# A change to a kernel

A Trainium2 kernel in raw Bass. Each change is traced through the code before it is run; then its result is given, and at the end why.

## The inputs

From the reference program:

~~~python
D_MODEL = 1024
BATCH = 1
SEQ = 512
DEPTH = 2
HEAD_DIM = 64
N_Q_HEADS = 8
N_KV_HEADS = 2
GQA_GROUP = N_Q_HEADS // N_KV_HEADS
WINDOW = 128
ROPE_THETA = 10000.0
RET_HEADS = 4
RET_QK_DIM = 128
RET_V_DIM = 2 * RET_QK_DIM
RET_CHUNK = 128
RET_THETA = 10000.0
D_FF = 4 * D_MODEL
EPS = 1e-6
ATT_Q = N_Q_HEADS * HEAD_DIM
ATT_KV = N_KV_HEADS * HEAD_DIM
RET_QK = RET_HEADS * RET_QK_DIM
RET_V = RET_HEADS * RET_V_DIM
SPLIT_SIZES = (ATT_Q, ATT_KV, ATT_KV, RET_QK, RET_QK, RET_V, RET_V, D_MODEL, D_MODEL)
W_IN = sum(SPLIT_SIZES)
SPLIT_POINTS = tuple(int(v) for v in np.cumsum(SPLIT_SIZES)[:-1])
CHUNK = 64
Q_BLOCK = 128
ATT_HEADS = 8
ATT_HEAD_DIM = 64
IDX_HEADS = 8
IDX_DIM = 64
TOPK_MAX = 256
ROPE_THETA_2 = 500000.0
ROPE_FRACTION_DIV = 4
GLA_HEADS = 4
GLA_DK = 128
GLA_DV = 256
GLA_GATE_RANK = 16
GLA_TAU = 16.0
D_FF_2 = 2816
CONV_WIDTH = 3
LN_EPS = 1e-5
DN_ALPHA = (2.0 * DEPTH) ** 0.25
DN_BETA = (8.0 * DEPTH) ** -0.25
IDXQ_WIDTH = IDX_HEADS * IDX_DIM
def setup_inputs(seed=0):
    out = dict(first_inputs(seed))
    for name, value in second_inputs(seed + 1).items():
        if name != "x":
            out[name + "_2"] = value
    return out
def setup_inputs(seed=0):
    import zlib
    import numpy as np
    out = dict(_drawn_inputs(seed))
    spreads = {}
    factors = {'sinks': 6.766,
     'gla_b_gate_2': 4.4,
     'gla_norm_g_2': 8.0,
     'b_mix_out_2': 2.699,
     'conv_b_2': 6.002}
    for name, (base, spread) in spreads.items():
        noise = np.random.default_rng([zlib.crc32(name.encode()), seed]).standard_normal(out[name].shape)
        drawn = base * np.exp(spread * noise) if base else spread * noise
        out[name] = __import__('jax').numpy.asarray(drawn.astype(out[name].dtype))
    for name, factor in factors.items():
        out[name] = (out[name] * factor).astype(out[name].dtype)
    return out
~~~

## The kernel

This version passes the check below. Parts that the changes do not touch are left out, as marked.

~~~python
from contextlib import ExitStack
import numpy as np
import concourse.bass as bass
from concourse import mybir
F32 = mybir.dt.float32
F32R = mybir.dt.float32r
I32 = mybir.dt.int32
ALU = mybir.AluOpType
ACT = mybir.ActivationFunctionType
AX = mybir.AxisListType.X
P = 128
D = 1024
S = 512
# ... lines 14 to 16 left out
EPS = 1e-6
# ... lines 18 to 21 left out
HD = 64
WINDOW = 128
RET_HEADS, RET_QK, RET_V = 4, 128, 256
# ... lines 25 to 27 left out
GLA_HEADS, GLA_DK, GLA_DV, GLA_RANK, GLA_TAU = 4, 128, 256, 16, 16.0
# ... lines 29 to 40 left out
def _stream(i):
# ... lines 42 to 59 left out
    for l in range(DEPTH):
        w = i["w_in_2"][l]
        aq, ak, av, iq, ik, iw, gq, gk, gv, glr, gr, ga, gb = np.split(
# ... lines 63 to 84 left out
VB = dict(gla_g=0, b_mix=8, ln1_g=16, ln1_b=24, ln2_g=32, ln2_b=40, conv_b=48, conv_w=92, g_final=224)
# ... lines 86 to 109 left out
def _constants():
# ... lines 111 to 115 left out
    half = HD // 2
# ... lines 117 to 150 left out
    def after(self, *names, own=True):
        need = {}
        for name in names:
            if name is None or (name not in self.marks and not self.marks.get("complete")):
                continue
            who, n = self.marks[name]
            need[who] = max(need.get(who, 0), n)
        if own:
            need[self.name] = self.n
        for who, n in need.items():
            if n > 0:
                self.eng.wait_ge(self.sems[who], n)
    def done(self, instruction, *name):
        instruction.then_inc(self.sem, 1)
        self.n += 1
        if name:
            self.marks[name if len(name) > 1 else name[0]] = (self.name, self.n)
def program(nc, stream, x_in, consts_in, rot_in, vec_in, wgate_in, pos_in, out, marks):
    ctx = ExitStack()
    with ctx:
# ... lines 171 to 174 left out
        X = sb("x", [P, KD, S])
# ... lines 176 to 181 left out
        AR = sb("arena", [P, 28, S])
        TMP = sb("tmp", [P, 4, S])
        CT = sb("ct", [P, CW])
        ROT = sb("rotary", [P, 2, S])
        VEC = sb("vec", [P, 2, VW])
        ST = sb("stats", [P, 108])
        WG = sb("w_gate", [32, S])
        PS = ctx.enter_context(nc.psum_tensor("ps", [P, 8, S], F32))
# ... lines 190 to 194 left out
        sems = dict(pe=sem("pe_done"), act=sem("act_done"), dve=sem("dve_done"), const=const_loaded,
                    down_full=down_full, down_added=down_added, x0=x_loaded[0], x1=x_loaded[1], x2=x_loaded[2],
                    x3=x_loaded[3])
# ... lines 198 to 212 left out
        def _(sp):
            for c in range(4):
                k = slice(2 * c, 2 * c + 2)
# ... lines 216 to 235 left out
        def at_a(l):
            n = NPA * l
            return dict(q=n, kv=n + 1, rq=n + 3, rk=n + 5, ga=n + 7, wa=n + 11, rv=n + 13, gb=n + 21, wb=n + 25,
                        wo=n + 29, ff=n + 33)
        def at_b(l):
            n = DEPTH * NPA + NPB * l
            return dict(q=n, k=n + 2, iq=n + 4, misc=n + 6, v=n + 7, ga=n + 9, gq=n + 13, wa=n + 15, gk=n + 17,
                        gv=n + 19, gb=n + 27, wb=n + 31, wo=n + 35, ff=n + 39)
# ... lines 244 to 264 left out
        def pairs_b(l):
            out = []
            for i in range(16):
                b, j = i // 4, i % 4
                out.append(dict(nk=(b + 1) * P, q=AR[:, j, b * P:(b + 1) * P], k=AR[:, 4 + j, 0:(b + 1) * P],
                                v=lambda kb, j=j: AR[:, 14 + kb, 2 * j * 64:(2 * j + 2) * 64],
                                mask=mask_b(b), weight=-NEG, sink=None,
                                ready=[("b", l, "mask", b)] + [("read", "b", l, "av", p, m) for p in range(2) for m in range(2)],
                                o=AR[:, 8 + j, b * P:(b + 1) * P]))
            return out
        def probs(i, nk):
            return TMP[:, 2 * (i % 2):2 * (i % 2) + 2, 0:nk]
# ... lines 277 to 281 left out
                next(work, None)
        def next_rot(l, t):
            return {("a", DEPTH - 1): 0}.get((t, l), l + 1 if t == "b" and l + 1 < DEPTH else None)
        def rg_unit(h, e):
            return AR[:, (6 + 4 * e if h % 2 else e), :]
        def bank_of(*name):
            return PS[:, marks.get(("bank",) + name, 0), :]
        def up_panel(ff, g, per):
            return ff if isinstance(g, int) and g == 0 else ff + 2 + per * (g - 1)
        def down_panel(ff, g, per, groups):
            if isinstance(g, int) and g == groups - 1:
                return ff + 2 + per * (groups - 1)
            return ff + 4 + per * g
        @block.tensor
        def _(pe):
# ... lines 297 to 306 left out
            def split_products(ps, k, last, wh, wl, xh, xl):
                pe.matmul(ps, wh, xh, start=(k == 0), stop=False)
                pe.matmul(ps, wh, xl, start=False, stop=False)
                return pe.matmul(ps, wl, xh, start=False, stop=last)
            def gemm_tiles(n, kt, ms, xh, xl, ready, name):
                s = n % 2
                pe.wait_ge(lo_ready, n + 3)
                for m in range(ms):
# ... lines 315 to 323 left out
                    bank_reader[b] = ("read",) + name(m)
# ... lines 325 to 330 left out
            def gemm_first(n, kt, ms, xh, xl, ready, name):
# ... lines 332 to 336 left out
                for k in range(kt):
                    T.after(ready(k), own=False)
                    for m in range(ms):
# ... lines 340 to 342 left out
                        if k == kt - 1:
                            T.done(mm, *name(m))
                            bank_reader[banks[m]] = ("read",) + name(m)
# ... lines 346 to 349 left out
            def tok_tiles(n, ready, name):
                s = n % 2
                pe.wait_ge(lo_ready, n + 3)
                for t in range(NB):
# ... lines 354 to 356 left out
                    for k in range(KD):
                        if t == 0:
                            T.after(ready(k), own=False)
                        ps = PS[:, b, (t % 2) * 256:(t % 2) * 256 + 256]
                        xh, xl = XH[:, k, t * P:(t + 1) * P], XL[:, k, t * P:(t + 1) * P]
                        wh, wl = WH[:, s, k * 256:(k + 1) * 256], WL[:, s, k * 256:(k + 1) * 256]
                        pe.matmul(ps, xh, wh, start=(k == 0), stop=False)
# ... lines 364 to 374 left out
            def column_sums(src, kt, bank, ready, after, name):
                T.after(*after, own=False)
                for k in range(kt):
                    T.after(ready(k), own=False)
                    mm = pe.matmul(PS[:, bank, :], CT[:, 128:256], src(k), start=(k == 0), stop=(k == kt - 1))
                    T.done(mm, *name, k)
                marks[name] = marks[name + (kt - 1,)]
# ... lines 382 to 521 left out
            for l in range(DEPTH):
# ... lines 523 to 528 left out
                def swap_a(j):
                    swapped(AR[:, j, :], CT[:, 256:384], 4 + j % 2,
                            [("read", t, l, "q", j), (t, l, "n1_scaled", KD - 1) if j < 2 else (t, l) + before[j]],
                            (t, l, "swap", j))
                gemm_first(w["q"], KD, 2, XH, XL, h_ready, lambda m: (t, l, "q", m))
                gemm(w["kv"], KD, 2, XH, XL, h_ready, lambda m: (t, l, "q", 4 + m))
# ... lines 535 to 539 left out
                T.after(("read", t, l, "q", 5), bank_reader[6], own=False)
# ... lines 541 to 555 left out
                def retention_swaps():
                    for j in range(8):
                        swapped(AR[:, 6 + j, :], CT[:, 384:512], 3,
                                [("read", t, l, "rqk", j), (t, l, "roped", 4 + j) if j else bank_reader[3]],
# ... lines 560 to 569 left out
                def fillers():
                    for h in range(RET_HEADS):
                        yield from gemm_tiles(w["rv"] + 2 * h + 1, KD, 2, XH, XL, h_ready, lambda m: (t, l, "rg", h, m))
                        if h + 1 < RET_HEADS:
# ... lines 574 to 580 stand in the diff
                    q, k, v = AR[:, 6 + h, :], AR[:, 10 + h, :], AR[:, 14 + 2 * (h % 2):16 + 2 * (h % 2), :].rearrange("p a (b e) -> p (a b) e", b=2)
                    run(fill)
                    T.after((t, l, "r_out_read", h - 1) if h else (t, l, "s_read", 15), own=False)
                    for c in range(NB):
# ... lines 585 to 593 left out
                    T.after((t, l, "kz", h), ("read", t, l, "rv", h, 0), ("read", t, l, "rv", h, 1),
                            (t, l, "state", h - 1, 3) if h else (t, l, "pt_read", 15), own=False)
                    for c in range(NB - 1):
                        mm = pe.matmul(PS[:, 6 + c // 2, (c % 2) * 256:(c % 2) * 256 + 256], TMP[:, 1, c * P:(c + 1) * P],
                                       v[:, c, :], start=True, stop=True)
                    T.done(mm, t, l, "kv", h)
                    run(fill, 2 if h + 1 < RET_HEADS else 1)
                    T.after((t, l, "rs_decayed", h), (t, l, "qx", h), (t, l, "state", h, 3), own=False)
                    for e in range(2):
                        for c in range(NB):
                            ps = PS[:, 4 + e, c * P:(c + 1) * P]
                            mm = pe.matmul(ps, v[:, c, e * P:(e + 1) * P], TMP[:, 0, c * P:(c + 1) * P],
                                           start=True, stop=(c == 0))
                            if c:
                                o = 4 * S + (c - 1) * 256 + e * P
                                mm = pe.matmul(ps, AR[:, o // S, o % S:o % S + P], TMP[:, 2, c * P:(c + 1) * P],
                                               start=False, stop=True)
                        T.done(mm, t, l, "r_out", h, e)
                run(fill)
                retention_squares(RET_HEADS - 1)
                bank_reader[3] = (t, l, "r_ms_read", 3)
                bank_reader[4] = bank_reader[5] = (t, l, "r_out_read", 3)
                bank_reader[6] = bank_reader[7] = (t, l, "state", 3, 3)
# ... lines 617 to 621 left out
            for l in range(DEPTH):
# ... lines 623 to 625 left out
                def swap_b(j):
                    swapped(AR[:, j, :], CT[:, 256:384], 4 + j % 2,
                            [("read", t, l, "q", j), (t, l, "rot_tables"), (t, l, "roped", j - 2) if j > 1 else bank_reader[4 + j]],
# ... lines 629 to 637 left out
                T.after(("read", t, l, "q", 13), bank_reader[6], own=False)
# ... lines 639 to 642 left out
                for i in range(12):
# ... lines 644 to 646 left out
                    for v in range(2):
                        h = slice(64 * v, 64 * v + 64)
# ... lines 649 to 676 left out
                for h in range(GLA_HEADS):
# ... lines 678 to 681 left out
                gemm_tok(w["gv"], h_ready, lambda m: (t, l, "gv", 0, m))
                ring[0] = 2
                gates = gate_tiles(l, w, t)
                def fillers():
                    for h in range(GLA_HEADS):
                        yield from gemm_tiles(w["gv"] + 2 * h + 1, KD, 2, XH, XL, h_ready, lambda m: (t, l, "gr", h, m))
# ... lines 688 to 698 stand in the diff
                    v = AR[:, 14 + 2 * (h % 2):16 + 2 * (h % 2), :].rearrange("p a (b e) -> p (a b) e", b=2)
# ... lines 700 to 716 stand in the diff
                        if c % 2 == 0 and c + 2 < 8:
                            kv(c + 2)
                            kv(c + 3)
                        T.after((t, l, "state", h, c), (t, l, "o_out_read", h - 1) if h and c == 0 else None, own=False)
                        for e in range(2):
                            mm = pe.matmul(PS[:, 6 + e, c * 64:(c + 1) * 64],
                                           AR[:, 12, (c % 2) * 256 + e * P:(c % 2) * 256 + (e + 1) * P],
                                           YSCR[:, KD + 4 + h, c * 64:(c + 1) * 64], start=True, stop=True)
                        T.done(mm, t, l, "g_out", h, c)
                        if c % 2:
# ... lines 727 to 737 stand in the diff
                for which in ("ln1", "ln2"):
                    if which == "ln2":
                        ffn(l, t, w["ff"], FF2_GROUPS, 2, *bases(t, l), lambda k: (t, l, "ln1_lo", k))
                    column_sums(lambda k: TMP[:, 2, :], 1, 4, lambda k: (t, l, which + "_sum", KD - 1), [bank_reader[4]],
                                (t, l, which + "_mean"))
                    bank_reader[4] = (t, l, which + "_centered", KD - 1)
                    column_sums(lambda k: TMP[:, k % 2, :], KD, 5, lambda k: (t, l, which + "_sq", k), [bank_reader[5]],
# ... lines 745 to 749 left out
        def _(act):
            A = Steps(act, "act", sems["act"], marks, sems)
            def hi(c, k=0, i=0, used=None):
# ... lines 753 to 761 left out
                act.activation(WH[:, s, :], RAW[:, s, :], ACT.Copy).then_inc(hi_ready, 1)
            def read(name, dst, func=ACT.Copy, *after, **kw):
                A.after(name, *after)
                A.done(act.activation(dst, bank_of(*name), func, **kw), *(("read",) + name))
            def split_hi(dst, src, after, name, own=True):
                A.after(*after, own=own)
                A.done(act.activation(dst, src, ACT.Copy), *name)
# ... lines 769 to 773 left out
            def norm_squares(t, l, which, x_ready):
                return squares(lambda k: X[:, k, :], KD, lambda k: TMP[:, k % 2, :], x_ready,
                               lambda k: (t, l, which + "_acc", max(k - 2, 1)) if k >= 2 else None, (t, l, which + "_sq"))
            def root(sums, n, eps, name, after):
                A.after(*after)
                e = 96 if eps == EPS else 97
                A.done(act.activation(TMP[:, 3, :], sums, ACT.Sqrt, scale=1.0 / n, bias=ST[:, e:e + 1]), *name)
            def attention(pairs, l, t, fillers):
                def exponentials(i):
                    U, c, pr = pairs[i], 8 * (i % 2), probs(i, pairs[i]["nk"])
                    A.after((t, l, "negmax", i))
                    for v in range(2):
                        if v:
                            A.after()
                        A.done(act.activation(pr[:, v, :], pr[:, v, :], ACT.Exp, bias=ST[:, c + 2 + v:c + 3 + v],
                                              scale=HD ** -0.5, accum_out=ST[:, c + 4 + v:c + 5 + v]), t, l, "exp", i)
                    if U["sink"] is not None:
                        A.after()
                        A.done(act.activation(ST[:, c + 6:c + 8], ST[:, c + 6:c + 8], ACT.Exp), t, l, "exp", i)
                def read_transposes(i):
                    nk = pairs[i]["nk"]
                    A.after((t, l, "pt", i), (t, l, "o", i - 2) if i >= 2 else None)
                    A.done(act.activation(probs_t(i, nk), PS[:, 6:8, 0:nk], ACT.Copy), t, l, "pt_read", i)
                def read_outputs(i):
                    A.after((t, l, "o", i))
                    for v in range(2):
                        if v:
                            A.after()
                        h = slice(64 * v, 64 * v + 64)
                        A.done(act.activation(pairs[i]["o"][h], PS[h, 2, v * P:(v + 1) * P], ACT.Copy), t, l, "o_read", i)
# ... lines 804 to 823 left out
            def mixer_gemms(l, w, t, gates, squared=iter(())):
# ... lines 825 to 838 left out
                if t == "b":
                    for k in range(KD):
                        A.after()
                        A.done(act.activation(X[:, k, :], X[:, k, :], ACT.Identity, scale=DN_ALPHA,
                                              bias=VEC[:, l % 2, VB["b_mix"] + k:VB["b_mix"] + k + 1]), t, l, "x_scaled", k)
# ... lines 844 to 851 left out
            def ffn(l, t, ff, groups, kt, base_t, base_d, base_h):
# ... lines 853 to 878 left out
                def up(gc, gi, i):
# ... lines 880 to 882 left out
                    for p in range(2):
# ... lines 884 to 896 left out
                        for m in range(2):
                            j = 2 * p + m
                            act.wait_ge(up_full, t0 + j + 1)
                            if kt == 2:
# ... lines 901 to 906 left out
                                tap, bias = VB["conv_w"] + 88 + ch, VB["conv_b"] + ch
                                act.activation(AR[:, j, :], PS[:, j, :], ACT.Identity, scale=VEC[:, l % 2, bass.ds(tap, 1)],
                                               bias=VEC[:, l % 2, bass.ds(bias, 1)]).then_inc(conv_begun, 1)
# ... lines 910 to 913 left out
                        if kt == 4:
                            for m in range(2):
# ... lines 916 to 919 left out
                                act.activation(YH[:, 4 * buf + j, :], AR[:, 4 + j, :], ACT.Copy).then_inc(hid_hi, 1)
                    if kt == 2:
                        for m in range(2):
# ... lines 923 to 925 left out
                            act.activation(YH[:, 2 * buf + m, :], AR[:, 6 + m, :], ACT.Copy).then_inc(hid_hi, 1)
# ... lines 927 to 955 left out
            def norm(t, l, which, squared, bank, second_panel, to_x=False):
# ... lines 957 to 964 left out
                for k in range(KD):
                    src = X[:, k, :] if to_x else TMP[:, k % 2, :]
# ... lines 967 to 970 left out
            for l in range(DEPTH):
# ... lines 972 to 979 left out
                for m in range(2):
                    read((t, l, "q", m), AR[:, m, :])
                hi(w["kv"] + 1)
                read((t, l, "q", 4), AR[:, 4, :])
                read((t, l, "q", 5), AR[:, 18, :])
                hi(w["q"] + 3)
                for m in range(2, 4):
                    read((t, l, "q", m), AR[:, m, :])
                A.after((t, l, "v_tok"))
                A.done(act.activation(AR[:, 5, :], PS[:, 6, :], ACT.Copy), t, l, "v_read")
                def retention_reads(p):
                    hi(w["rq"] + p + 1)
                    for m in range(2):
                        read((t, l, "rqk", 2 * p + m), AR[:, 6 + 2 * p + m, :])
                        yield
                def filler_reads():
                    for p in range(1, 4):
                        yield from retention_reads(p)
                    for p in range(4):
                        hi(w["ga"] + p + 1)
                        for m in range(2):
                            read((t, l, "ga", 2 * p + m), G[:, 2 * p + m, :], ACT.Sigmoid)
# ... lines 1002 to 1011 left out
                def rv_reads(h):
                    hi(w["rv"] + 2 * h + 1)
                    for m in range(2):
                        read((t, l, "rv", h, m), AR[:, 14 + 2 * (h % 2) + m, :], ACT.Copy, (t, l, "ao_lo", 3),
                             (t, l, "r_out", h - 2, 1) if h >= 2 else None)
                        yield
                gates = gate_reads(l, w, t)
                def retention_fill_reads():
                    for h in range(RET_HEADS):
                        hi(w["rv"] + 2 * h + 2)
                        for m in range(2):
                            read((t, l, "rg", h, m), rg_unit(h, m), ACT.Silu,
                                 (t, l, "r_gated", h - 2, m) if h >= 2 else (t, l, "r_out", h - 1, 1) if h else None)
# ... lines 1025 to 1031 left out
                for h in range(RET_HEADS + 1):
                    run(reads)
                    if h < RET_HEADS:
                        A.after((t, l, "rkt", h), (t, l, "kv", h - 1) if h else (t, l, "pt", 15))
# ... lines 1036 to 1042 stand in the diff
                            i = 2 * (h - 1) + e
                            split_hi(YH[:, i, :], AR[:, 18 + e, :], [(t, l, "r_gated", h - 1, e), (t, l, "wa", 7)],
                                     (t, l, "r_hi", i))
# ... lines 1046 to 1052 stand in the diff
                            A.done(act.activation(AR[:, 18 + e, :], PS[:, 4 + e, :], ACT.Copy), t, l, "r_copied", h, e)
                        marks[(t, l, "r_out_read", h)] = ("act", A.n)
                squared = norm_squares(t, l, "n2", lambda k: ("read", t, l, "wo", k))
                mixer_gemms(l, w, t, gates, squared)
# ... lines 1057 to 1063 left out
            for l in range(DEPTH):
# ... lines 1065 to 1067 left out
                for i in range(7):
                    if i:
                        hi(w["q"] + i + 1)
                    for m in range(2):
                        read((t, l, "q", j), AR[:, j if j < 13 else 18, :])
                        j += 1
                def tok_reads(n, name):
                    for p in range(2):
                        hi(n + p + 1)
                        for m in range(2):
                            u0 = (14 if name == "av" else 4) + 2 * m
                            A.after((t, l, name, p, m))
                            A.done(act.activation(AR[:, u0:u0 + 2, p * 256:(p + 1) * 256],
                                                  bank_of(t, l, name, p, m).rearrange("p (a b) -> p a b", a=2), ACT.Copy),
                                   "read", t, l, name, p, m)
# ... lines 1083 to 1092 left out
                def filler_reads():
                    for p in range(4):
                        hi(w["ga"] + p + 1)
                        for m in range(2):
                            read((t, l, "ga", 2 * p + m), G[:, 2 * p + m, :], ACT.Sigmoid)
                            yield
                    for p in range(2):
                        hi(w["gq"] + p + 1)
                        for m in range(2):
                            read((t, l, "gq", 2 * p + m), YSCR[:, KD + 4 + 2 * p + m, :])
# ... lines 1103 to 1106 left out
                for n in range(NB):
                    A.after((t, l, "gate", n), (t, l, "la", n - 2) if n >= 2 else None)
                    A.done(act.activation(TMP[:, n % 2, :], PS[:, 4 + n % 2, :], ACT.Abs))
                    A.after()
                    A.done(act.activation(TMP[:, n % 2, :], TMP[:, n % 2, :], ACT.Exp, scale=-1.0))
                    A.after()
                    A.done(act.activation(TMP[:, n % 2, :], TMP[:, n % 2, :], ACT.Ln, bias=1.0), t, l, "soft", n)
                for _ in tok_reads(w["gk"], "gk"):
                    pass
                for n in range(NB):
                    A.after((t, l, "decay", n), (t, l, "kd", n - 2) if n >= 2 else (t, l, "la", 3))
                    A.done(act.activation(TMP[:, n % 2, :], PS[:, 4 + n % 2, :], ACT.Exp), t, l, "decay_read", n)
                A.after((t, l, "totals"))
                A.done(act.activation(ST[:, 64:96], PS[:, 6, 0:32], ACT.Exp), t, l, "totals_read")
# ... lines 1121 to 1128 stand in the diff
                    for h in range(GLA_HEADS):
                        hi(w["gv"] + 2 * h + 2)
                        for m in range(2):
                            read((t, l, "gr", h, m), AR[:, 8 + 2 * (h % 2) + m, :], ACT.Silu,
                                 (t, l, "r_gated", h - 2, m) if h >= 2 else (t, l, "totals"))
                            yield
                        if h + 1 < GLA_HEADS:
                            yield from gv_reads(h + 1)
# ... lines 1137 to 1143 stand in the diff
                        split_hi(YH[:, 2 * h + e, :], AR[:, 18 + e, :], [(t, l, "r_gated", h, e), (t, l, "wa", 7)],
                                 (t, l, "r_hi", 2 * h + e))
                for _ in gv_reads(0):
                    pass
                reads = filler_reads()
                for h in range(GLA_HEADS + 1):
# ... lines 1150 to 1152 left out
                    if h:
                        root(PS[:, 3, :], GLA_DV, LN_EPS, (t, l, "o_ms_read", h - 1), [(t, l, "o_ms", h - 1), "eps"])
                    run(reads)
                    if h < GLA_HEADS:
# ... lines 1157 to 1159 left out
                    if h < GLA_HEADS:
                        for e in range(2):
                            A.after((t, l, "g_out", h, 7), (t, l, "r_lo", 2 * h - 1) if h else None)
                            A.done(act.activation(AR[:, 18 + e, :], PS[:, 6 + e, :], ACT.Copy, scale=GLA_DK ** -0.5),
                                   t, l, "o_copied", h, e)
# ... lines 1165 to 1167 left out
                for which, gain in (("ln1", VB["ln1_g"]), ("ln2", VB["ln2_g"])):
                    for _ in squares(lambda k: X[:, k, :], KD, lambda k: TMP[:, k % 2, :], lambda k: (t, l, which + "_centered", k),
# ... lines 1170 to 1172 left out
                    root(PS[:, 5, :], D, LN_EPS, (t, l, which + "_root"), [(t, l, which + "_ms"), "eps"])
                    if which == "ln1" or l + 1 < DEPTH:
                        hi(w["ff"] + 1 if which == "ln1" else at_b(l + 1)["q"] + 1)
                    for k in range(KD):
                        g = gain + k
                        A.after((t, l, which + "_scaled", k))
                        A.done(act.activation(X[:, k, :], X[:, k, :], ACT.Identity, scale=VEC[:, l % 2, g:g + 1],
                                              bias=VEC[:, l % 2, g + 8:g + 9]), t, l, which + "_x", k)
# ... lines 1181 to 1184 left out
                    if which == "ln1":
                        for k in range(KD):
                            A.after((t, l, "ln1_lo", k))
                            A.done(act.activation(X[:, k, :], X[:, k, :], ACT.Copy, scale=DN_ALPHA), t, l, "x2_scaled", k)
                        ffn(l, t, w["ff"], FF2_GROUPS, 2, *bases(t, l))
        @block.vector
        def _(dve):
            V = Steps(dve, "dve", sems["dve"], marks, sems)
            dve.sem_inc(down_added, CREDIT)
            V.done(dve.memset(ST[:, 96:97], EPS))
            V.done(dve.memset(ST[:, 97:98], LN_EPS), "eps")
# ... lines 1196 to 1198 left out
            def rope(x, ps, name, after, part=TMP[:, 2, :]):
                V.after(*after)
                V.done(dve.tensor_tensor(part, ps, ROT[:, 1, :], ALU.mult))
                V.after()
                V.done(dve.tensor_tensor(x, x, ROT[:, 0, :], ALU.mult))
                V.after()
                V.done(dve.tensor_tensor(x, x, part, ALU.add), *name)
            def inverse_root(after):
                V.after(*after)
                V.done(dve.reciprocal(TMP[:, 3, :], TMP[:, 3, :]))
            def sums(src, ready, name):
                for k in range(1, KD):
                    a = src(0) if k == 1 else TMP[:, 2, :]
                    V.after(ready(0) if k == 1 else None, ready(k))
                    V.done(dve.tensor_tensor(TMP[:, 2, :], a, src(k), ALU.add), *name, k)
# ... lines 1214 to 1335 left out
            def ffn(l, t, groups, kt, base_t, base_d, base_h, adding):
                base_c = (base_d - 8 * FF1_GROUPS * DEPTH) // 2 if kt == 2 else 0
                V.after(*[(t, l, "x2_scaled", k) for k in range(KD)] if kt == 2 else [])
                def up(gc, gi, i):
# ... lines 1340 to 1342 left out
                    for p in range(2):
                        if kt == 2:
                            for m in range(2):
                                j = 2 * p + m
                                ch = 2 * g + m + (2 * FF2_GROUPS if p else 0)
                                for tap in (1, 2):
# ... lines 1349 to 1354 left out
                                    ins = dve.scalar_tensor_tensor(AR[:, j, tap:S], PS[:, j, 0:n], wv, AR[:, j, tap:S],
                                                                   ALU.mult, ALU.add)
                                    ins.then_inc(tap_added if tap == 1 else up_read, 1)
                        if kt == 4:
                            for m in range(2):
# ... lines 1360 to 1363 left out
                                dve.tensor_tensor(AR[:, 4 + j, :], AR[:, j, :], AR[:, j, :], ALU.mult)\
# ... lines 1365 to 1370 left out
                    if kt == 2:
                        for m in range(2):
# ... lines 1373 to 1376 left out
                            dve.tensor_tensor(AR[:, 6 + m, :], AR[:, 4 + m, :], AR[:, 2 + m, :], ALU.mult)\
# ... lines 1378 to 1382 left out
                def down(gc, gi, i):
                    g = gc + gi * i
                    for m in range(8):
                        dve.wait_ge(down_full, CREDIT + base_d + 8 * g + m + 1)
                        dve.wait_ge(down_added, CREDIT + base_d + 8 * g + m - 7)
                        dve.tensor_tensor(X[:, m, :], X[:, m, :], PS[:, 4 + m % 4, :], ALU.add).then_inc(down_added, 1)
# ... lines 1389 to 1406 left out
            for l in range(DEPTH):
# ... lines 1408 to 1410 left out
                V.done(dve.tensor_scalar(ST[:, 16:24], VEC[:, l % 2, o:o + 8], -1.0, None, ALU.mult))
# ... lines 1412 to 1423 left out
                attention(pairs_a(l), l, t, retention_ropes(), 1)
                branch_gate(l, t)
                def per_chunk(c0):
                    return CT[:, c0:c0 + P].unsqueeze(1).broadcast_to([P, NB, P])
# ... lines 1428 to 1433 stand in the diff
                        V.done(dve.tensor_tensor(chunks(TMP[:, 0, :]), chunks(PS[:, 4, :]), per_chunk(dec), ALU.mult),
                               t, l, "rs_decayed", h)
                        V.after()
                        V.done(dve.tensor_tensor(chunks(TMP[:, 2, :]), chunks(AR[:, 6 + h, :]), per_chunk(xi), ALU.mult),
                               t, l, "qx", h)
                    if h:
                        inverse_root([(t, l, "r_ms_read", h - 1)])
                        for e in range(2):
                            V.after((t, l, "r_copied", h - 1, e))
                            V.done(dve.tensor_tensor(AR[:, 18 + e, :], AR[:, 18 + e, :], TMP[:, 3, :], ALU.mult))
                            V.after(("read", t, l, "rg", h - 1, e))
                            V.done(dve.tensor_tensor(AR[:, 18 + e, :], AR[:, 18 + e, :], rg_unit(h - 1, e), ALU.mult),
                                   t, l, "r_gated", h - 1, e)
                    if h < RET_HEADS:
                        g_chunk = float(np.exp(np.log1p(-2.0 ** (-5.0 - h)) * P))
                        flat = AR[:, 4:6, :].rearrange("p a s -> p (a s)")
                        V.after((t, l, "kv", h))
                        V.done(dve.tensor_copy(flat[:, 0:256], PS[:, 6, 0:256]), t, l, "state", h, 1)
                        for c in (1, 2):
                            ps = PS[:, 6, 256:512] if c == 1 else PS[:, 7, 0:256]
                            V.after()
                            V.done(dve.scalar_tensor_tensor(flat[:, 256 * c:256 * c + 256], flat[:, 256 * c - 256:256 * c],
                                                            g_chunk, ps, ALU.mult, ALU.add), t, l, "state", h, c + 1)
# ... lines 1457 to 1464 left out
            for l in range(DEPTH):
# ... lines 1466 to 1469 left out
                iw = ST[:, 32:64].rearrange("p (n h) -> p n h", n=NB)
                V.after((t, l, "iw"))
                V.done(dve.tensor_scalar(iw, PS[:, 6, :].rearrange("p (n c) -> p n c", n=NB)[:, :, 32:40], 8 ** -0.5, None,
                                         ALU.mult), t, l, "iw_read")
# ... lines 1474 to 1482 left out
                for b in range(1, NB):
                    sc = mask_b(b)
                    for h in range(8):
# ... lines 1486 to 1488 left out
                        wcol = ST[:, 32 + 8 * b + h:33 + 8 * b + h]
                        if h == 0:
                            V.done(dve.tensor_scalar(sc, src, wcol, None, ALU.mult), t, l, "acc", u)
                        else:
                            V.done(dve.scalar_tensor_tensor(sc, src, wcol, sc, ALU.mult, ALU.add), t, l, "acc", u)
                    V.after()
                    V.done(dve.memset(sc[0:64, b * P + 64:(b + 1) * P], NEG))
                def top_k():
                    for b in range(1, NB):
                        sc, other, best = mask_b(b), AR[:, 12, 0:(b + 1) * P], ST[:, 24:32]
# ... lines 1499 to 1510 left out
                for n in range(NB):
                    V.after((t, l, "soft", n), (t, l, "ao_hi", 3))
                    V.done(dve.scalar_tensor_tensor(AR[:, 8 + n, :], PS[:, 4 + n % 2, :], 0.0, TMP[:, n % 2, :],
                                                    ALU.min, ALU.subtract), t, l, "la", n)
                for n in range(NB):
# ... lines 1516 to 1522 stand in the diff
                    if c == 0:
                        V.done(dve.tensor_copy(new, ps), t, l, "state", h, c)
# ... lines 1525 to 1535 stand in the diff
                        V.after((t, l, "o_sq", h, e))
                        V.done(dve.scalar_tensor_tensor(AR[:, 18 + e, :], AR[:, 18 + e, :], VEC[:, l % 2, g:g + 1],
                                                        TMP[:, 3, :], ALU.mult, ALU.mult))
# ... lines 1539 to 1547 stand in the diff
                    if h:
                        inverse_root([(t, l, "o_ms_read", h - 1)])
                    if h < GLA_HEADS:
                        state(h, 4)
                        state(h, 5)
                    if h:
                        gate(h - 1)
# ... lines 1555 to 1564 stand in the diff
                        ffn(l, t, FF2_GROUPS, 2, *bases(t, l), x_sums(t, l, "ln2"))
                    for k in range(KD):
                        V.after((t, l, which + "_mean"), own=False)
                        V.done(dve.scalar_tensor_tensor(X[:, k, :], PS[:, 4, :], -1.0 / D, X[:, k, :], ALU.mult, ALU.add),
# ... lines 1569 to 1571 left out
                    for k in range(KD + 1):
                        if k < KD:
                            V.after((t, l, which + "_sq", k), (t, l, which + "_inverse"), own=False)
                            V.done(dve.tensor_tensor(X[:, k, :], X[:, k, :], TMP[:, 3, :], ALU.mult), t, l, which + "_scaled", k)
# ... lines 1576 to 1606 left out
~~~

## The check

Each version is built for the chip and then run in the instruction-level simulator with its race detector on. The run must end, and the outputs must be finite and agree with the reference within bounds. A version can fail by a data race, a semaphore race, a deadlock, NaN or inf, wrong values, a read of memory that it has not written, or a refusal by the build. The simulator fills memory that was never written with NaN and refuses most reads of bytes that still belong to an earlier tile. The race detector takes semaphore waits and drains, with what follows from them, as order. Queue order serves between TensorE's matmuls and transposes, except in the row-tile case below; on another engine it does not order a compute instruction's write after an earlier compute instruction's read, whatever the distance. It also counts as data races, when nothing orders them, two engines on one PSUM bank and 32-partition quadrant, reads included; two matmuls from different row tiles of one tiling mode into one bank and quadrant; and two Pool instructions in which different Q7 cores both read or both write the same 16 partitions, the cores being counted from each operand's start partition. A wait on an engine's compute instruction covers its earlier compute instructions. Most reads of SBUF or PSUM bytes last written under another tensor's name are refused, padding included.

## Change 1, to the kernel above

~~~diff
--- before.py
+++ after.py
@@ -574,7 +574,7 @@
                             yield from tok_tiles(w["rv"] + 2 * h + 2, h_ready, lambda m: (t, l, "rv", h + 1, m))
                     yield from gates
                 def retention_squares(h):
-                    column_sums(lambda e: AR[:, 2 + e, :], 2, 3, lambda e: (t, l, "r_sq", h, e),
+                    column_sums(lambda e: AR[:, 2, :], 1, 3, lambda e: (t, l, "r_sq_sum", h),
                                 [(t, l, "r_ms_read", h - 1) if h else bank_reader[3]], (t, l, "r_ms", h))
                 fill = fillers()
                 for h in range(RET_HEADS):
@@ -688,11 +688,8 @@
                         if h + 1 < GLA_HEADS:
                             yield from tok_tiles(w["gv"] + 2 * h + 2, h_ready, lambda m: (t, l, "gv", h + 1, m))
                     yield from gates
-                def mean(h):
-                    column_sums(lambda e: AR[:, 18 + e, :], 2, 2, lambda e: (t, l, "o_copied", h, e),
-                                [(t, l, "o_centered", h - 1, 1) if h else bank_reader[2]], (t, l, "o_mean", h))
                 def variance(h):
-                    column_sums(lambda e: TMP[:, e, :], 2, 3, lambda e: (t, l, "o_sq", h, e),
+                    column_sums(lambda e: TMP[:, 0, :], 1, 3, lambda e: (t, l, "o_sq_sum", h),
                                 [(t, l, "o_ms_read", h - 1) if h else bank_reader[3]], (t, l, "o_ms", h))
                 fill = fillers()
                 for h in range(GLA_HEADS):
@@ -700,17 +697,13 @@
                     T.after(("read", t, l, "gv", h, 0), ("read", t, l, "gv", h, 1), (t, l, "totals_read"),
                             (t, l, "kd", 3), own=False)
                     def kv(c):
-                        hp = 64 * (c % 2)
-                        if c % 2:
-                            T.after()
-                        else:
+                        hp, half = 64 * (c % 2), (c // 2) % 2 * 256
+                        if c % 2 == 0:
                             T.after((t, l, "state", h, c - 3) if c >= 4 else ((t, l, "state", h - 1, c + 5) if h else None),
                                     own=False)
-                        T.done(pe.matmul(PS[:, 4 + (c // 2) % 2, (c % 2) * 256:(c % 2) * 256 + 256],
+                        T.done(pe.matmul(PS[:, 4 + c % 2, half:half + 256],
                                          AR[hp:hp + 64, 4 + c // 2, h * P:(h + 1) * P],
                                          v[hp:hp + 64, c // 2, :], start=True, stop=True), t, l, "gkv", h, c)
-                    if h:
-                        mean(h - 1)
                     kv(0)
                     kv(1)
                     for c in range(8):
@@ -727,11 +720,10 @@
                             run(fill)
                         if c == 1 and h:
                             variance(h - 1)
-                mean(GLA_HEADS - 1)
                 run(fill, 2)
                 variance(GLA_HEADS - 1)
-                bank_reader[2], bank_reader[3] = (t, l, "o_centered", 3, 1), (t, l, "o_ms_read", 3)
-                bank_reader[4], bank_reader[5] = (t, l, "state", 3, 5), (t, l, "state", 3, 7)
+                bank_reader[3] = (t, l, "o_ms_read", 3)
+                bank_reader[4] = bank_reader[5] = (t, l, "state", 3, 7)
                 bank_reader[6] = bank_reader[7] = (t, l, "o_out_read", 3)
                 mixer_gemms(l, w, t, gates)
                 ring[0] = 4
@@ -1036,7 +1028,7 @@
                         z = CA["zeta"] + h
                         A.done(act.activation(TMP[:, 1, :], PS[:, 5, :], ACT.Copy, scale=CT[:, z:z + 1]), t, l, "kz", h)
                     if h:
-                        root(PS[:, 3, :], RET_V, EPS, (t, l, "r_ms_read", h - 1), [(t, l, "r_ms", h - 1, 1), "eps"])
+                        root(PS[:, 3, :], RET_V, EPS, (t, l, "r_ms_read", h - 1), [(t, l, "r_ms", h - 1), "eps"])
                     run(reads)
                     if h:
                         for e in range(2):
@@ -1046,7 +1038,7 @@
                     if h < RET_HEADS:
                         run(reads, 2 if h + 1 < RET_HEADS else 1)
                         for e in range(2):
-                            A.after((t, l, "r_out", h, 1), (t, l, "r_ms", h - 1, 1) if h else None)
+                            A.after((t, l, "r_out", h, 1), (t, l, "r_ms", h - 1) if h else None)
                             A.done(act.activation(AR[:, 2 + e, :], PS[:, 4 + e, :], ACT.Square), t, l, "r_sq", h, e)
                         for e in range(2):
                             A.after((t, l, "r_lo", 2 * h - 1) if h else None)
@@ -1121,8 +1113,11 @@
                 def gv_reads(h):
                     hi(w["gv"] + 2 * h + 1)
                     for m in range(2):
-                        read((t, l, "gv", h, m), AR[:, 14 + 2 * (h % 2) + m, :], ACT.Copy,
-                             (t, l, "g_out", h - 2, 7) if h >= 2 else None)
+                        A.after((t, l, "gv_mean", h, m), (t, l, "g_out", h - 2, 7) if h >= 2 else None)
+                        for c in range(2):
+                            e, mean = slice(256 * c, 256 * c + 256), 4 * (h % 2) + 2 * m + c
+                            A.done(act.activation(AR[:, 14 + 2 * (h % 2) + m, e], bank_of(t, l, "gv", h, m)[:, e],
+                                                  ACT.Identity, bias=ST[:, mean:mean + 1]), "read", t, l, "gv", h, m)
                         yield
                 gates = gate_reads(l, w, t)
                 def filler_reads():
@@ -1137,7 +1132,7 @@
                     yield from gates
                 def gla_squares(h):
                     for e in range(2):
-                        A.after((t, l, "o_centered", h, e), (t, l, "kd", 3), (t, l, "o_ms", h - 1) if h else None)
+                        A.after((t, l, "o_copied", h, e), (t, l, "kd", 3), (t, l, "o_ms", h - 1) if h else None)
                         A.done(act.activation(TMP[:, e, :], AR[:, 18 + e, :], ACT.Square), t, l, "o_sq", h, e)
                 def gla_hi(h):
                     for e in range(2):
@@ -1428,6 +1423,9 @@
                 def chunks(ap):
                     return ap.rearrange("p (c i) -> p c i", c=NB)
                 for h in range(RET_HEADS + 1):
+                    if h:
+                        V.after((t, l, "r_sq", h - 1, 0), (t, l, "r_sq", h - 1, 1))
+                        V.done(dve.tensor_tensor(AR[:, 2, :], AR[:, 2, :], AR[:, 3, :], ALU.add), t, l, "r_sq_sum", h - 1)
                     if h < RET_HEADS:
                         dec, xi = CA["decay"] + h * P, CA["xi"] + h * P
                         V.after((t, l, "rs", h), (t, l, "r_out", h - 1, 1) if h else (t, l, "pt", 15))
@@ -1516,7 +1514,7 @@
                     V.after((t, l, "decay_read", n), *[("read", t, l, "gk", p, n // 2) for p in range(2)])
                     V.done(dve.tensor_tensor(AR[:, 4 + n, :], AR[:, 4 + n, :], TMP[:, n % 2, :], ALU.mult), t, l, "kd", n)
                 def state(h, c):
-                    ps = PS[:, 4 + (c // 2) % 2, (c % 2) * 256:(c % 2) * 256 + 256]
+                    ps = PS[:, 4 + c % 2, (c // 2) % 2 * 256:(c // 2) % 2 * 256 + 256]
                     new, old = AR[:, 12, (c % 2) * 256:(c % 2) * 256 + 256], AR[:, 12, ((c + 1) % 2) * 256:((c + 1) % 2) * 256 + 256]
                     V.after((t, l, "gkv", h, c | 1), (t, l, "totals_read"),
                             (t, l, "g_out", h, c - 2) if c >= 2 else ((t, l, "g_out", h - 1, c + 6) if h else None))
@@ -1525,11 +1523,12 @@
                     else:
                         V.done(dve.scalar_tensor_tensor(new, old, ST[:, 64 + 8 * h + c:65 + 8 * h + c], ps,
                                                         ALU.mult, ALU.add), t, l, "state", h, c)
-                def centre(h):
-                    for e in range(2):
-                        V.after((t, l, "o_mean", h), (t, l, "o_copied", h, e))
-                        V.done(dve.scalar_tensor_tensor(AR[:, 18 + e, :], PS[:, 2, :], -1.0 / GLA_DV, AR[:, 18 + e, :],
-                                                        ALU.mult, ALU.add), t, l, "o_centered", h, e)
+                def value_mean(h, m):
+                    mean = ST[:, 4 * (h % 2) + 2 * m:4 * (h % 2) + 2 * m + 2]
+                    V.after((t, l, "gv", h, m), ("read", t, l, "gv", h - 2, m) if h >= 2 else None)
+                    V.done(dve.tensor_reduce(mean, bank_of(t, l, "gv", h, m).rearrange("p (c e) -> p c e", c=2), AX, ALU.add))
+                    V.after()
+                    V.done(dve.tensor_scalar(mean, mean, -1.0 / GLA_DV, None, ALU.mult), t, l, "gv_mean", h, m)
                 def gate(h):
                     for e in range(2):
                         g = VB["gla_g"] + 2 * h + e
@@ -1539,9 +1538,12 @@
                         V.after(("read", t, l, "gr", h, e))
                         V.done(dve.tensor_tensor(AR[:, 18 + e, :], AR[:, 18 + e, :], AR[:, 8 + 2 * (h % 2) + e, :], ALU.mult),
                                t, l, "r_gated", h, e)
+                value_mean(0, 0)
+                value_mean(0, 1)
                 for h in range(GLA_HEADS + 1):
                     if h:
-                        centre(h - 1)
+                        V.after((t, l, "o_sq", h - 1, 0), (t, l, "o_sq", h - 1, 1))
+                        V.done(dve.tensor_tensor(TMP[:, 0, :], TMP[:, 0, :], TMP[:, 1, :], ALU.add), t, l, "o_sq_sum", h - 1)
                     for c in range(4):
                         if h < GLA_HEADS:
                             state(h, c)
@@ -1555,10 +1557,14 @@
                     if h < GLA_HEADS:
                         state(h, 6)
                         state(h, 7)
+                    if h + 1 < GLA_HEADS:
+                        value_mean(h + 1, 0)
                     if h:
                         for e in range(2):
                             i = 2 * (h - 1) + e
                             lo(YL[:, i, :], AR[:, 18 + e, :], YH[:, i, :], [(t, l, "r_hi", i)], (t, l, "r_lo", i))
+                    if h + 1 < GLA_HEADS:
+                        value_mean(h + 1, 1)
                 mixer_gemms(l, t)
                 for which in ("ln1", "ln2"):
                     if which == "ln2":
~~~

### Trace

1. The diff, in order.
- PE `retention_squares`: one matmul over `AR[:, 2, :]` into bank 3, waiting on `r_sq_sum`.
- PE GLA: `mean` removed (bank 2); `variance` becomes one matmul over `TMP[:, 0, :]` into bank 3.
- PE `kv(c)`: output moves from bank `4 + (c // 2) % 2`, half `c % 2`, to bank `4 + c % 2`, half `(c // 2) % 2`. The odd-c `T.after()` is removed.
- PE tail: `mean(GLA_HEADS - 1)` goes; `bank_reader` 2, 4 and 5 change.
- ACT retention: the mark `("r_ms", h-1, 1)` becomes `("r_ms", h-1)`.
- ACT `gv_reads`: two Identity activations per panel half, biased by ST columns 0 to 7, after `gv_mean`.
- ACT `gla_squares`: waits on `o_copied` instead of `o_centered`.
- DVE: adds `r_sq_sum` and `o_sq_sum`, replaces `centre` by `value_mean`, and gives `state` the new bank formula.

2. Retention sum. DVE waits on `r_sq` (h-1, 0) and (h-1, 1), then adds AR unit 3 into unit 2. ACT next writes those units for head h after `("r_ms", h-1)`. That matmul waits on `r_sq_sum` (h-1), so the DVE reads and write are ordered before ACT's writes. `rg_unit` uses units 0 and 1 or 6 and 10, so it does not overlap. `column_sums` sets `marks[name]` from `name + (0,)` when kt is 1, so the new mark exists. Closed.

3. Is centring v equivalent? Each output is a linear combination over tokens of rows of v, and the mean over its 256 value columns is the same combination of the row means. `value_mean` reduces [P, 2, 256] to [P, 2] and scales by -1/256. The bias is then per token and per block, matching `v[:, c, :]`. The values agree in exact arithmetic.

4. ST columns 0 to 7 and the new reads. Head h uses base `4 * (h % 2)`, plus `2 * m`, two columns each: head 0 uses 0 to 3, head 1 uses 4 to 7, head 2 uses 0 to 3 again after `("read", ..., "gv", h-2, m)`. Attention used 0 to 15 earlier; eps and totals lie elsewhere. The DVE reduce takes one PSUM input, and ACT reads the bank only after `gv_mean`, so DVE and ACT reads of that bank are ordered. The Trainium skill's page "PSUM" permits VectorE and ScalarE reads of PSUM. PE reuses the bank after the ACT mark, whose second instruction carries the name. Closed.

5. Can the new waits form a cycle? PE fills at c = 1, 3, 5, 7 of head h are gr(h,0), gr(h,1), gv(h+1,0), gv(h+1,1), if `run(fill)` advances one tile. `state(h, 7)` needs `gkv(h, 7)`, issued at c = 4, and `g_out(h, 5)`, issued before the gv(h+1,0) fill. So `value_mean(h+1, 0)` after `state(h, 7)` is reachable. `o_sq_sum(h-1)` now stands before `state(h, 0)`. It would cycle if ACT read gr(h,0) before `gla_squares(h-1)`. The lines around ACT 1150 to 1152 are left out, so this cannot be settled by printed code. No printed line shows a cycle.

6. `kv` and row tiles. Even c reads partitions 0 to 63, odd c reads 64 to 127. kv(0), kv(2), kv(4), kv(6) all go to bank 4, and the odd ones to bank 5. Two row tiles therefore no longer share a bank, so removing the odd `T.after()` does not create a PE-against-PE conflict. That suspicion closes.

7. `kv` against `state`: does PE write a bank while DVE reads its other half? With h = 0:
- kv(0) goes to bank 4, columns 0 to 255; kv(1) goes to bank 5, columns 0 to 255. For c = 0 and h = 0 the wait list holds only None.
- Loop c = 0: `if c % 2 == 0 and c + 2 < 8:` issues kv(2) to bank 4, columns 256 to 511, and kv(3) to bank 5, columns 256 to 511. For c = 2 and h = 0 there is again no state wait.
- Only afterwards comes `T.after((t, l, "state", h, c), ...)`.
- DVE `state(0, 0)` reads bank 4, columns 0 to 255, after `(t, l, "gkv", h, c | 1)`, which is gkv(0, 1).

So once kv(1) is complete, DVE may read bank 4 for `state(0, 0)` while PE writes bank 4 for kv(2). PE does not wait for `state(0, 0)` before kv(2), and DVE does not wait for kv(2) before `state(0, 0)`. The columns are disjoint, but the bank is one and both accesses span all four quadrants: the matmul has 128 stationary columns and the copy has 128 partitions. Likewise `state(0, 1)` reads bank 5 against kv(3).

8. Do later heads gain an order? For h = 1, kv(2) waits on `state(h-1, c+5)` = state(0, 7), an earlier head, which says nothing of `state(1, 0)`. Middle trip: at c = 2, kv(4) waits on `state(h, 1)` and writes bank 4, half 0; `state(h, 2)` reads bank 4, half 1, after gkv(h, 3). Nothing orders these two. At c = 4, kv(6) waits on `state(h, 3)`, while `state(h, 4)` reads bank 4 after gkv(h, 5); unordered again. The former layout put pairs (0,1) and (4,5) in bank 4 and (2,3) and (6,7) in bank 5, so the pair being read and the pair being written stood in different banks. The wait on `state(h, c-3)` was enough then and is short by one pair now.

9. The head boundary: kv(0) of h = 1 waits on `state(0, 5)`, and state(0, 6) and state(0, 7) read half 1 of banks 4 and 5. PE has already waited on both through the c = 6 and c = 7 `T.after`. Closed.

10. The rest. Does `o_sq_sum` write TMP unit 0 safely? The next `gla_squares` waits on `o_ms` of the earlier head, which follows the sum. Bank 2 is no longer touched in the GLA loop, so its earlier `bank_reader` stands. `bank_reader[4] = bank_reader[5] = state(3, 7)` covers all earlier DVE reads. Closed.

11. Weighing. The fault in steps 7 and 8 lies in the printed lines and is present in every head. The Trainium skill's "PSUM" page says two engines on one bank and quadrant collide even at disjoint columns, and asks for guarding by bank and quadrant rather than address. The check counts exactly that as a data race. The possible cycle of step 5 rests on unseen lines and ranks below. The forecast is a data race on bank 4 between kv(2) and `state(0, 0)`.

Verdict before the run: it fails with a data race (chance of passing: 4 in 100).

### Result

The version failed with a data race.

~~~text
PsumBankConflict: PSUM bank conflict (core 0): DVE READ(ps) and the earlier PE WRITE(ps) both use PSUM bank 4, partitions 0-31, and nothing orders them: the earlier instruction is PE instruction #8573 and engine DVE is only synchronized with PE instructions through #8572.
Prior Instruction I-8895 :  PE Matmult out=[dt.float32@ps_set+2304:[[4096, 128], [1, 256]]] in=[dt.float32@arena_set+7424:[[14336, 64], [1, 256]], dt.float32@arena_set+2560:[[14336, 64], [1, 128]]] start_tensor_calc=True stop_tensor_calc=True tile_size=(64, 128) tile_position=(0, 0)  update:S[pe_done]++1
Current Instruction I-22199 : DVE TensorCopy wait:S[dve_done]>=907 out=[dt.float32@arena_set+6144:[[14336, 128], [1, 256]]] in=[dt.float32@ps_set+2048:[[4096, 128], [1, 256]]]  update:S[dve_done]++1
~~~

## Trying a fix

Steps 7 and 8 found this fault: PE #8573 is kv(2), bank 4 columns 256 to 511 (`ps_set+2304`), DVE I-22199 is `state(0, 0)` (`ps_set+2048`), ordered only through #8572, kv(1). Each even `kv(c)` needs the previous pair read. `o_sq_sum` also moves, for step 5's doubt.

~~~diff
--- before.py
+++ after.py
@@ -700,5 +700,5 @@
                         hp, half = 64 * (c % 2), (c // 2) % 2 * 256
                         if c % 2 == 0:
-                            T.after((t, l, "state", h, c - 3) if c >= 4 else ((t, l, "state", h - 1, c + 5) if h else None),
+                            T.after((t, l, "state", h, c - 1) if c else ((t, l, "state", h - 1, 7) if h else None),
                                     own=False)
                         T.done(pe.matmul(PS[:, 4 + c % 2, half:half + 256],
@@ -1542,10 +1542,10 @@
                 value_mean(0, 1)
                 for h in range(GLA_HEADS + 1):
+                    for c in range(4):
+                        if h < GLA_HEADS:
+                            state(h, c)
                     if h:
                         V.after((t, l, "o_sq", h - 1, 0), (t, l, "o_sq", h - 1, 1))
                         V.done(dve.tensor_tensor(TMP[:, 0, :], TMP[:, 0, :], TMP[:, 1, :], ALU.add), t, l, "o_sq_sum", h - 1)
-                    for c in range(4):
-                        if h < GLA_HEADS:
-                            state(h, c)
                     if h:
                         inverse_root([(t, l, "o_ms_read", h - 1)])
~~~

Each pair is read before the next is written, and the two row tiles keep separate banks. The new waits close no cycle: `state(h, 3)` needs `g_out(h, 1)`, issued before kv(4), and `state(h, 5)` needs `g_out(h, 3)`, issued before kv(6). `variance` at c = 1 now needs `state(h, 3)`, whose inputs are already issued. The main risk is a cycle of `value_mean(h + 1, 1)` with left-out ACT lines, so passing is likely but not sure. Chance of passing: 77 in 100.

The patched version passed the check.

The pass confirms that kv and `state` no longer meet unordered in banks 4 and 5, and in the simulator only, as the patched version was not run on a chip. The patch cures the fault and keeps the separate banks. It gives up writing a pair while the previous one is read. The `state(h - 1, 7)` wait repeats what step 9 found. Moving `o_sq_sum` guesses at left-out ACT lines, and no run tested it alone.

## Why change 1 failed

The deciding rule is that two engines' accesses to one PSUM bank and quadrant need an order between them, even at disjoint columns; it comes from the check and the message. Before the change, blocks 0 and 1 stood in one bank and blocks 2 and 3 in another, so the kept wait sufficed. The Trainium skill's "PSUM" page gives measurements in which such overlapping accesses raised a hardware error and most colliding reads returned wrong data, so both are to be expected on a chip where the accesses overlap in time; this version was not run there.

The trace in hindsight. The forecast was right. Steps 7 and 8 decided it and hold. One detail of step 1 is false: `bank_reader[5]` was already `(t, l, "state", 3, 7)` and keeps that value, so only entries 2 and 4 change. Step 5 rested partly on left-out lines and on a condition about `run(fill)`. The patched version moves `o_sq_sum` behind `state(h, 3)`, so its pass does not settle whether the old place made a cycle. It keeps `value_mean` where the change put it, and no cycle arose there. The pass also bears out the closures of steps 2 to 4, whose lines the patch leaves alone.

To carry over. When matmul outputs are re-packed into different PSUM banks, recheck each kept wait per bank and quadrant: one engine's write of a block and another engine's read in the same bank and quadrant need an order, in either direction, even at disjoint columns.
